# A change to a kernel

A Trainium2 kernel in Tile. Each change is traced through the code before it is run; then its result is given, and at the end why.

## The inputs

From the reference program:

~~~python
D_MODEL = 1024
BATCH = 1
SEQ = 2048
DEPTH = 1
D_MIX = D_MODEL
S5_WIDTH = D_MIX // 4
S5_GROUP = 16
S5_GROUPS = S5_WIDTH // S5_GROUP
S5_STATE = 64
S5_MIN_DECAY = 1e-4
GLA_WIDTH = D_MIX // 2
GLA_HEADS = 4
GLA_DV = GLA_WIDTH // GLA_HEADS
GLA_DK = GLA_DV // 2
GLA_KEY_WIDTH = GLA_HEADS * GLA_DK
GLA_GATE_RANK = 16
GLA_TAU = 16.0
GLA_CHUNK = 64
LRU_WIDTH = D_MIX - S5_WIDTH - GLA_WIDTH
LRU_BLOCKS = 8
LRU_BLOCK = LRU_WIDTH // LRU_BLOCKS
LRU_CONV = 4
LRU_C = 8.0
D_FF = 4 * D_MODEL
DEEPNORM_ALPHA = (2 * DEPTH) ** 0.25
DEEPNORM_BETA = (8 * DEPTH) ** -0.25
LN_EPS = 1e-5
RMS_EPS = 1e-6
SPLIT_SIZES = (S5_WIDTH, GLA_KEY_WIDTH, GLA_KEY_WIDTH, GLA_WIDTH, GLA_WIDTH,
               GLA_GATE_RANK, LRU_WIDTH, LRU_WIDTH)
D_IN = sum(SPLIT_SIZES)
kernel_name = 'hymba_style_s5_gla_rglru_deepnorm'
_first_inputs = setup_inputs
_narrow_inputs = setup_inputs
~~~

The reference program's inputs, by name, type and shape:

~~~text
x: float32 [1, 2048, 1024]
ln_in_g: float32 [1024]
ln_in_b: float32 [1024]
w_in: float32 [1, 1024, 2320]
s5_lambda_re: float32 [1, 16, 64]
s5_lambda_im: float32 [1, 16, 64]
s5_log_dt: float32 [1, 16]
s5_b_re: float32 [1, 16, 64, 16]
s5_b_im: float32 [1, 16, 64, 16]
s5_c_re: float32 [1, 16, 16, 64]
s5_c_im: float32 [1, 16, 16, 64]
s5_d: float32 [1, 256]
s5_w_glu: float32 [1, 256, 256]
gla_w_gate_up: float32 [1, 16, 256]
gla_b_gate: float32 [1, 256]
gla_norm_g: float32 [1, 128]
lru_conv_w: float32 [1, 4, 256]
lru_conv_b: float32 [1, 256]
lru_w_r: float32 [1, 8, 32, 32]
lru_b_r: float32 [1, 256]
lru_w_i: float32 [1, 8, 32, 32]
lru_b_i: float32 [1, 256]
lru_lambda: float32 [1, 256]
w_out: float32 [1, 1024, 1024]
ln1_g: float32 [1, 1024]
ln1_b: float32 [1, 1024]
mlp_w1: float32 [1, 1024, 4096]
mlp_w2: float32 [1, 4096, 1024]
ln2_g: float32 [1, 1024]
ln2_b: float32 [1, 1024]
~~~

## The kernel

This version passes the check below. Parts that the changes do not touch are left out, as marked.

~~~python
import math
from contextlib import ExitStack
import concourse.bass as bass
import concourse.tile as tile
from concourse import mybir
from concourse.masks import make_identity
from concourse._compat import with_exitstack
F32 = mybir.dt.float32
F32R = mybir.dt.float32r
I32 = mybir.dt.int32
AF = mybir.ActivationFunctionType
ALU = mybir.AluOpType
P = 128
SEQ = 2048
D = 1024
KD = D // P
DFF = 4096
ALPHA = 2.0 ** 0.25
LN_EPS = 1e-5
RMS_EPS = 1e-6
TAU_INV = 1.0 / 16.0
BLK = 512
NBLK = SEQ // BLK
C_U, C_Q, C_K, C_V, C_R, C_GZ, C_LX, C_LG = 0, 256, 512, 768, 1280, 1792, 1808, 2064
NCH = SEQ // 8
# ... lines 26 to 33 left out
):
    nc = tc.nc
    V, S, G, T = nc.vector, nc.scalar, nc.gpsimd, nc.tensor
    PSUM = bass.MemoryType.PSUM
    xf = x[0]
    of = out[0]
    w_in_v = w_in[0].rearrange("(k p) c -> p k c", p=P)
    w1_v = mlp_w1[0].rearrange("(k p) f -> p k f", p=P)
    def load(dst, src):
        nc.sync.dma_start(dst, src)
    def store(dst, src):
        nc.sync.dma_start(dst, src)
    def gload(dst, src):
        nc.gpsimd.dma_start(dst, src)
    gstore = gload
    const = ctx.enter_context(tc.tile_pool(name="const", bufs=1))
    dram = ctx.enter_context(tc.tile_pool(name="dram", bufs=1, space=bass.MemoryType.DRAM))
    actp = ctx.enter_context(tc.tile_pool(name="actp", bufs=1))
    wp = ctx.enter_context(tc.tile_pool(name="wp", bufs=4))
    rowp = ctx.enter_context(tc.tile_pool(name="rowp", bufs=2))
    wst = ctx.enter_context(tc.tile_pool(name="wst", bufs=2))
    gbp = ctx.enter_context(tc.tile_pool(name="gbp", bufs=2))
    smallp = ctx.enter_context(tc.tile_pool(name="smallp", bufs=4))
    psp = ctx.enter_context(tc.tile_pool(name="psp", bufs=1, space=PSUM))
    PS_BUFS = {"mm": 3, "tp": 1, "gla": 2, "s5": 1, "lru": 1}
    def psum(tag, shape, nm):
        return psp.tile(shape, F32, tag=tag, name=nm, bufs=PS_BUFS[tag])
    ring = ["mm", "gla", "mm", "s5", "mm", "gla", "lru"]
    ring_at = [0]
    def psum_any(shape, nm):
        ring_at[0] = (ring_at[0] + 1) % len(ring)
        return psum(ring[ring_at[0]], shape, nm)
    h_d = dram.tile([SEQ, D], F32, name="h_d")
    mix_d = dram.tile([KD, P, SEQ], F32, name="mix_d")
    u_d = dram.tile([SEQ, 256], F32, name="u_d")
    y_d = dram.tile([SEQ, 256], F32, name="y_d")
    s5w_d = dram.tile([P, 16, 5, P], F32, name="s5w_d")
    tab_d = dram.tile([P, 16, 2, NCH + 1], F32, name="tab_d")
    ident = const.tile([P, P], F32, name="ident")
    make_identity(nc, ident)
    cst = const.tile([P, 8], F32, name="cst")
    for i, v in enumerate((1.0, -0.5, -1.0, 0.5)):
        G.memset(cst[:, i:i + 1], v)
    one_c, mhalf_c, mone_c, half_c = (cst[:, i:i + 1] for i in range(4))
    act = actp.tile([P, 2, KD, 2, BLK], F32R, name="act")
    def f(ap):
        return ap.bitcast(F32)
    def split(pair, src):
        S.activation(pair[:, 0], src, AF.Copy)
        V.tensor_tensor(pair[:, 1], src, f(pair[:, 0]), op=ALU.subtract)
    def ln_gb(g_ap, b_ap, nm):
        g_t = gbp.tile([P, D], F32, tag="gb", name=f"g_{nm}")
        b_t = gbp.tile([P, D], F32, tag="gb", name=f"b_{nm}")
        load(g_t, g_ap.partition_broadcast(P))
        load(b_t, b_ap.partition_broadcast(P))
        return g_t, b_t
    def ln_row(r, gb, nm):
        st = smallp.tile([P, 2, 6], F32, tag="lnst", name=f"st_{nm}")
        for c in range(2):
            V.bn_stats(st[:, c, :], r[:, c * 512:(c + 1) * 512])
        mv = smallp.tile([P, 2], F32, tag="lnmv", name=f"mv_{nm}")
        V.bn_aggr(mv, st)
        rs = smallp.tile([P, 2], F32, tag="lnrs", name=f"rs_{nm}")
        V.tensor_scalar(rs[:, 0:1], mv[:, 1:2], LN_EPS, None, op0=ALU.add)
        G.tensor_tensor(rs[:, 1:2], rs[:, 0:1], mhalf_c, op=ALU.pow)
        V.scalar_tensor_tensor(r, r, mv[:, 0:1], gb[0], op0=ALU.subtract, op1=ALU.mult)
        V.scalar_tensor_tensor(r, r, rs[:, 1:2], gb[1], op0=ALU.mult, op1=ALU.add)
    def rows_to_act(r, half, t, nm):
        for kh in range(2):
            tp = psum("tp", [P, 4, P], f"tp_{nm}_{kh}")
            for j in range(4):
                k = 4 * kh + j
                T.transpose(tp[:, j, :], r[:, k * P:(k + 1) * P], ident)
            hi = act[:, half, 4 * kh:4 * kh + 4, 0, t * P:(t + 1) * P]
            lo = act[:, half, 4 * kh:4 * kh + 4, 1, t * P:(t + 1) * P]
            S.activation(hi, tp, AF.Copy)
            V.tensor_tensor(lo, tp, f(hi), op=ALU.subtract)
    def col2(ap, nm):
        t = const.tile([P, 2], F32, name=nm)
        load(t, ap.rearrange("(c p) -> p c", p=P))
        return t
    gb_in = ln_gb(ln_in_g, ln_in_b, "in")
    def fill_act(b):
        for t in range(4):
            tok = b * BLK + t * P
            r = rowp.tile([P, D], F32, tag="row", name=f"xr_{b}_{t}")
            load(r, xf[tok:tok + P, :])
            ln_row(r, gb_in, f"in{b}_{t}")
            store(h_d[tok:tok + P, :], r)
            rows_to_act(r, b % 2, t, f"h{b}_{t}")
    def unit(shape, srcs, nm):
        st = wst.tile([P] + shape, F32, tag="wst", name=f"st_{nm}")
        for ix, src in srcs:
            load(st[ix], src)
        pr = wp.tile([P, 2] + shape, F32R, tag="w", name=f"w_{nm}")
        split(pr, st)
        return pr
    ALL = slice(None)
    def unit_in(c0, w, k0=0, nk=KD, nm="w", c1=None, w1n=0):
        srcs = [((ALL, ALL, slice(0, w)), w_in_v[:, k0:k0 + nk, c0:c0 + w])]
        if w1n:
            srcs.append(((ALL, ALL, slice(w, w + w1n)), w_in_v[:, k0:k0 + nk, c1:c1 + w1n]))
        return unit([nk, w + w1n], srcs, nm)
    def lru_params():
        pr = {}
        pr["cb"] = col2(lru_conv_b[0], "lcb")
        pr["br"] = col2(lru_b_r[0], "lbr")
        pr["bi"] = col2(lru_b_i[0], "lbi")
        cw = const.tile([P, 2, 4], F32, name="lcw")
        for ct in range(2):
            for j in range(4):
                load(cw[:, ct, j:j + 1], lru_conv_w[0][j, ct * P:(ct + 1) * P].rearrange("(p o) -> p o", o=1))
        pr["cw"] = cw
        bd = const.tile([P, 2, 2, P], F32, name="lbd")
        V.memset(bd, 0.0)
        for wi, w in enumerate((lru_w_r, lru_w_i)):
            for blk in range(8):
                ct, q = divmod(blk, 4)
                load(bd[32 * q:32 * q + 32, ct, wi, 32 * q:32 * q + 32], w[0][blk])
        pr["bd"] = bd
        lam = col2(lru_lambda[0], "llam")
        e = const.tile([P, 2], F32, name="lru_e")
        w_ = const.tile([P, 8], F32, name="lru_w")
        V.tensor_scalar(w_[:, 0:2], lam, -1.0, None, op0=ALU.mult)
        V.tensor_tensor(w_[:, 2:4], lam, w_[:, 0:2], op=ALU.min)
        exp_acc(e, w_[:, 2:4], const, "lru", (P, 2))
        V.tensor_scalar(w_[:, 4:6], e, 2.0, None, op0=ALU.add)
        V.reciprocal(w_[:, 4:6], w_[:, 4:6])
        V.tensor_tensor(w_[:, 4:6], w_[:, 4:6], e, op=ALU.mult)
        z = w_[:, 4:6]
        V.tensor_tensor(w_[:, 6:8], z, z, op=ALU.mult)
        z2 = w_[:, 6:8]
        q_ = const.tile([P, 2], F32, name="lru_q")
        cf = [2.0 / (2 * i + 1) for i in range(8)]
        V.tensor_scalar(q_, z2, cf[7], None, op0=ALU.mult)
        for i in range(6, 0, -1):
            V.scalar_tensor_tensor(q_, q_, cf[i], z2, op0=ALU.add, op1=ALU.mult)
        V.scalar_tensor_tensor(q_, q_, cf[0], z, op0=ALU.add, op1=ALU.mult)
        c4 = const.tile([P, 2], F32, name="lru_c4")
        V.tensor_scalar(w_[:, 0:2], w_[:, 0:2], 0.0, None, op0=ALU.max)
        V.tensor_tensor(c4, q_, w_[:, 0:2], op=ALU.add)
        V.tensor_scalar(c4, c4, 4.0, None, op0=ALU.mult)
        pr["c4"] = c4
        c8n = const.tile([P, 2], F32, name="lru_c8n")
        V.tensor_scalar(c8n, c4, -2.0, None, op0=ALU.mult)
        pr["c8n"] = c8n
        carry = const.tile([P, 2], F32, name="lru_carry")
        V.memset(carry, 0.0)
        pr["carry"] = carry
        return pr
    MAGIC = 12582912.0
    def exp_acc(dst, src, pool, nm, shape):
        a = [pool.tile(list(shape), F32, name=f"ea{i}_{nm}") for i in range(4)]
        ni = pool.tile(list(shape), I32, name=f"eai_{nm}")
        xc, n, r, p = a
        V.tensor_scalar(xc, src, -88.0, 88.3, op0=ALU.max, op1=ALU.min)
        V.tensor_scalar(n, xc, 1.0 / math.log(2.0), MAGIC, op0=ALU.mult, op1=ALU.add)
        V.tensor_scalar(n, n, MAGIC, None, op0=ALU.subtract)
# ... lines 192 to 196 left out
        V.tensor_scalar(ni, n, 127.0, 8388608.0, op0=ALU.add, op1=ALU.mult)
        V.tensor_scalar(p, p, 1.0, None, op0=ALU.add)
        V.tensor_tensor(dst, p, ni.bitcast(F32), op=ALU.mult)
    def gla_params():
        pr = {}
        bg = const.tile([P, 2], F32, name="gbg")
        load(bg, gla_b_gate[0].rearrange("(c p) -> p c", p=P))
        pr["bg"] = bg
        ng = const.tile([P, 1], F32, name="gng")
        load(ng, gla_norm_g[0].rearrange("(p o) -> p o", o=1))
        pr["ng"] = ng
        wgu = const.tile([16, 256], F32, name="wgu")
        load(wgu, gla_w_gate_up[0])
        pr["wgu"] = wgu
        cm = const.tile([P, 4, 64], F32, name="cmask")
# ... lines 212 to 214 left out
        mk = const.tile([P, 1, 1, 64], I32, name="mk")
        mf = const.tile([P, 64], F32, name="mf")
# ... lines 217 to 222 left out
        lz = const.tile([P, 4, 2, 64], F32, name="lz")
        scb = const.tile([P, 2, 2, P], F32, name="scb")
        kz = const.tile([P, 2, 2, P], F32, name="kz")
# ... lines 226 to 231 left out
    s5["rho"] = const.tile([P, 16], F32, name="s5rho")
    s5["carry"] = const.tile([P, 16], F32, name="s5carry")
    s5["apr"] = const.tile([P, 16, 9], F32, name="s5apr")
    s5["api"] = const.tile([P, 16, 9], F32, name="s5api")
    s5["bb1"] = None
    def dup_load(dst, src_pg):
        load(dst[0:64], src_pg)
        load(dst[64:128], src_pg)
    def s5_setup1(pool):
        def t16(nm):
            return pool.tile([P, 16], F32, name=f"s5_{nm}")
        def TT(o_, a, b, op):
            V.tensor_tensor(o_, a, b, op=op)
# ... lines 245 to 250 left out
        lrdt, th, mag = t16("lrdt"), t16("th"), t16("mag")
# ... lines 252 to 257 left out
        V.tensor_scalar(n, n, MAGIC, None, op0=ALU.subtract)
# ... lines 259 to 265 left out
        V.scalar_tensor_tensor(sp, sp, 1.0, r, op0=ALU.add, op1=ALU.mult)
# ... lines 267 to 269 left out
        V.tensor_scalar(cp, cp, 1.0, None, op0=ALU.add)
        ni = pool.tile([P, 16], I32, name="s5_ni")
        b0 = pool.tile([P, 16], I32, name="s5_b0")
        b1 = pool.tile([P, 16], I32, name="s5_b1")
# ... lines 274 to 276 left out
        V.tensor_scalar(b0, ni, 1, None, op0=ALU.bitwise_and)
# ... lines 278 to 281 left out
        V.tensor_scalar(b1, ni, 2, None, op0=ALU.bitwise_and)
# ... lines 283 to 285 left out
        V.tensor_scalar(n, n, 1.0, None, op0=ALU.add)
        V.tensor_copy(ni, n)
        V.tensor_scalar(b1, ni, 2, None, op0=ALU.bitwise_and)
# ... lines 289 to 312 left out
        fr, fi, den, am1 = t16("fr"), t16("fi"), t16("den"), t16("am1")
# ... lines 314 to 317 left out
        V.tensor_scalar(am1, ar, 1.0, None, op0=ALU.subtract)
# ... lines 319 to 327 left out
        b_1 = pool.tile([P, 16, 16], F32, name="s5_b1t")
        b_2 = pool.tile([P, 16, 16], F32, name="s5_b2t")
        tb = pool.tile([P, 16, 16], F32, name="s5_tb")
# ... lines 331 to 347 left out
        for hf in range(2):
            for o_, (a, b) in ((c1p, (s5_c_re, s5_c_im)), (c2p, (s5_c_im, s5_c_re))):
                ct_ = pool.tile([P, P], F32, tag="s5_cst", name="s5_cst")
# ... lines 351 to 357 left out
        lb = pool.tile([P, 16, 2, 17], F32, name="s5_lb")
        la = pool.tile([P, 16, 2, 17], F32, name="s5_la")
        wp_ = pool.tile([P, 16, 2, 8], F32, name="s5_wp")
        wq_ = pool.tile([P, 16, 2, 8], F32, name="s5_wq")
        def square(oc, os, ic, is_):
            TT(t1, ic, ic, ALU.mult)
            TT(t2, is_, is_, ALU.mult)
            TT(z, ic, is_, ALU.mult)
            TT(oc, t1, t2, ALU.subtract)
            V.tensor_scalar(os, z, 2.0, None, op0=ALU.mult)
        for _ in range(3):
            square(cs, sn, cs, sn)
        for lst in (lb, la):
# ... lines 371 to 375 left out
            while m < 16:
                src = lst[:, :, :, 1:m + 1]
                cm = lst[:, :, 0:1, m:m + 1].to_broadcast([P, 16, 2, m])
                sm = lst[:, :, 1:2, m:m + 1].to_broadcast([P, 16, 2, m])
                TT(wp_[:, :, :, 0:m], src, cm, ALU.mult)
                TT(wq_[:, :, :, 0:m], src, sm, ALU.mult)
                TT(lst[:, :, 0, m + 1:2 * m + 1], wp_[:, :, 0, 0:m], wq_[:, :, 1, 0:m], ALU.subtract)
                TT(lst[:, :, 1, m + 1:2 * m + 1], wp_[:, :, 1, 0:m], wq_[:, :, 0, 0:m], ALU.add)
                m *= 2
            if lst is lb:
                V.tensor_copy(cs, lb[:, :, 0, 16])
                V.tensor_copy(sn, lb[:, :, 1, 16])
            yield
        for g in range(16):
            tb4 = pool.tile([P, 2, NCH + 1], F32, tag="s5_tab", name="s5_tab")
            p_ = pool.tile([P, 16, 16], F32, tag="s5_p", name="s5_p")
            q_ = pool.tile([P, 16, 16], F32, tag="s5_q", name="s5_q")
            shp = [P, 16, 16]
            bc = lb[:, g, 0, 0:16].unsqueeze(1).to_broadcast(shp)
            bs = lb[:, g, 1, 0:16].unsqueeze(1).to_broadcast(shp)
            ac = la[:, g, 0, 0:16].unsqueeze(2).to_broadcast(shp)
            as_ = la[:, g, 1, 0:16].unsqueeze(2).to_broadcast(shp)
            oc = tb4[:, 0, 0:NCH].rearrange("p (a b) -> p a b", b=16)
            os = tb4[:, 1, 0:NCH].rearrange("p (a b) -> p a b", b=16)
            G.tensor_tensor(p_, ac, bc, op=ALU.mult)
            G.tensor_tensor(q_, as_, bs, op=ALU.mult)
            G.tensor_tensor(oc, p_, q_, op=ALU.subtract)
            G.tensor_tensor(p_, ac, bs, op=ALU.mult)
            G.tensor_tensor(q_, as_, bc, op=ALU.mult)
            V.scalar_tensor_tensor(os, p_, -1.0, q_, op0=ALU.mult, op1=ALU.subtract)
            V.tensor_copy(tb4[:, 0, NCH:NCH + 1], la[:, g, 0, 16:17])
            V.tensor_scalar(tb4[:, 1, NCH:NCH + 1], la[:, g, 1, 16:17], -1.0, None, op0=ALU.mult)
            store(tab_d[:, g], tb4)
            if g % 2 == 1:
                yield
    def s5_setup2(pool):
        def TT(o_, a, b, op):
            V.tensor_tensor(o_, a, b, op=op)
        bb1, bb2, c1p, c2p = s5["bb1"], s5["bb2"], s5["c1p"], s5["c2p"]
        apr, api = s5["apr"], s5["api"]
        dsk = pool.tile([16, 16], F32, name="s5_dsk")
        load(dsk, s5_d[0].rearrange("(g c) -> c g", c=16))
        aps = pool.tile([P, 16, 9], F32, name="s5_aps")
        V.tensor_copy(aps, api)
        V.tensor_scalar(aps[0:64], aps[0:64], -1.0, None, op0=ALU.mult)
        for bt in range(8):
            gs = slice(2 * bt, 2 * bt + 2)
            w5 = pool.tile([P, 2, 5, P], F32, tag="s5_w5", name="s5_w5", bufs=2)
            xa = pool.tile([P, 2, 8, 16], F32, tag="s5_xa", name="s5_xa")
            xb = pool.tile([P, 2, 9, 16], F32, tag="s5_xb", name="s5_xb")
            o1 = pool.tile([P, 2, 9, 16], F32, tag="s5_o1", name="s5_o1")
# ... lines 427 to 436 left out
            xr = pool.tile([P, 2, 8, 16], F32, tag="s5_xr", name="s5_xr")
# ... lines 438 to 461 left out
            for j in range(2):
                g = 2 * bt + j
                T.matmul(tps[:, j, :], bb1[:, g, :], o1[:, j, 0:8].rearrange("p d c -> p (d c)"),
                         start=True, stop=True)
            tf = pool.tile([16, 2, P], F32, tag="s5_tf", name="s5_tf")
            V.tensor_copy(tf, tps)
# ... lines 468 to 472 left out
            for i in range(8):
                load(w5[16 * i:16 * i + 16, :, 2, 16 * i:P], tf[:, :, 0:P - 16 * i])
            store(s5w_d[:, gs], w5)
            yield
    gla = {}
    lru = {}
    def lru_unit(b, ct, xl, lg):
        pr = lru["p"]
        for s in range(2):
            o = 256 * s
            nm = f"{b}_{ct}_{s}"
            xc = lru["pool"].tile([P, 256], F32, tag="l_xc", name=f"xc_{nm}")
            V.tensor_scalar(xc, xl[:, o + 3:o + 259], pr["cw"][:, ct, 3:4], pr["cb"][:, ct:ct + 1],
                            op0=ALU.mult, op1=ALU.add)
            for j in range(3):
                V.scalar_tensor_tensor(xc, xl[:, o + j:o + j + 256], pr["cw"][:, ct, j:j + 1], xc,
                                       op0=ALU.mult, op1=ALU.add)
            ps = psum("lru", [P, 2, 256], f"lps_{nm}")
            for wi in range(2):
                T.matmul(ps[:, wi, :], pr["bd"][:, ct, wi, :], xc, start=True, stop=True)
            rt = lru["pool"].tile([P, 256], F32, tag="l_r", name=f"lr_{nm}")
            gi = lru["pool"].tile([P, 256], F32, tag="l_gi", name=f"lgi_{nm}")
            pt = lru["pool"].tile([P, 256], F32, tag="l_p", name=f"lp_{nm}")
            S.activation(rt, ps[:, 0, :], AF.Sigmoid, bias=pr["br"][:, ct:ct + 1])
            S.activation(gi, ps[:, 1, :], AF.Sigmoid, bias=pr["bi"][:, ct:ct + 1])
            S.activation(pt, rt, AF.Exp, scale=pr["c8n"][:, ct:ct + 1])
            S.activation(rt, rt, AF.Tanh, scale=pr["c4"][:, ct:ct + 1])
            V.tensor_tensor(xc, xc, gi, op=ALU.mult)
            S.activation(gi, rt, AF.Sqrt)
            V.scalar_tensor_tensor(rt, pt, 1.0, rt, op0=ALU.add, op1=ALU.mult)
            V.scalar_tensor_tensor(xc, pt, 1.0, xc, op0=ALU.add, op1=ALU.mult)
            V.tensor_scalar(rt, rt, -1.0, 1.0, op0=ALU.mult, op1=ALU.add)
            V.tensor_tensor(xc, xc, gi, op=ALU.mult)
            V.tensor_tensor_scan(gi, rt, xc, pr["carry"][:, ct:ct + 1], op0=ALU.mult, op1=ALU.add)
            V.tensor_copy(pr["carry"][:, ct:ct + 1], gi[:, 255:256])
            V.tensor_tensor(gi, gi, lg[:, o:o + 256], op=ALU.mult)
            tok = b * BLK + o
            gstore(mix_d[6 + ct][:, tok:tok + 256], gi)
    def gla_unit(b, hp, s, q, k, v, gzT, sr, st):
        pr = gla["p"]
        pool = gla["pool"]
        o = 256 * s
        nm = f"{b}_{hp}_{s}"
        pg = psum("gla", [P, 256], f"pg_{nm}")
        T.matmul(pg, pr["wgu"][:, hp * P:hp * P + P], gzT[0:16, o:o + 256], start=True, stop=True)
        a_ = pool.tile([P, 256], F32, tag="g_a", name=f"ga_{nm}")
        b_ = pool.tile([P, 256], F32, tag="g_b", name=f"gb_{nm}")
        c_ = pool.tile([P, 256], F32, tag="g_c", name=f"gc_{nm}")
        d_ = pool.tile([P, 256], F32, tag="g_d", name=f"gd_{nm}")
        bg = pr["bg"][:, hp:hp + 1]
        warm = smallp.tile([P, 1], F32, tag="g_warm", name=f"warm_{nm}")
        S.activation(c_, pg, AF.Abs, bias=bg)
        S.activation(warm, one_c, AF.Ln)
        V.tensor_scalar(b_, pg, bg, 0.0, op0=ALU.add, op1=ALU.min)
        S.activation(c_, c_, AF.Exp, scale=-1.0)
        S.activation(c_, c_, AF.Ln, bias=one_c)
        V.tensor_tensor(b_, b_, c_, op=ALU.subtract)
        V.tensor_tensor_scan(a_, pr["cm"].rearrange("p c i -> p (c i)"), b_, 0.0, op0=ALU.mult, op1=ALU.add)
        av = a_.rearrange("p (c i) -> p c i", i=64)
        S.activation(c_, a_, AF.Exp, scale=TAU_INV)
        S.activation(d_, a_, AF.Exp, scale=-TAU_INV)
        V.tensor_tensor(b_.rearrange("p (c i) -> p c i", i=64), av[:, :, 63:64].to_broadcast([P, 4, 64]), av,
                        op=ALU.subtract)
        S.activation(b_, b_, AF.Exp, scale=TAU_INV)
        dec = smallp.tile([P, 4], F32, tag="g_dec", name=f"dec_{nm}")
        S.activation(dec, av[:, :, 63], AF.Exp, scale=TAU_INV)
        lz = pr["lz"]
        for h in range(2):
            rows = slice(64 * h, 64 * h + 64)
            V.tensor_tensor(lz[rows, :, h, :], q[rows, o:o + 256].rearrange("p (c i) -> p c i", i=64),
                            c_[rows].rearrange("p (c i) -> p c i", i=64), op=ALU.mult)
        V.tensor_tensor(d_, d_, k[:, o:o + 256], op=ALU.mult)
        V.tensor_tensor(b_, b_, k[:, o:o + 256], op=ALU.mult)
        ps = psum("gla", [P, 2, 2, 64], f"gps_{nm}")
# ... lines 547 to 566 left out
        for c in range(4):
            states.append(st)
            ns = pool.tile([P, P], F32, tag=f"g_s", name=f"gs_{nm}_{c}", bufs=6)
# ... lines 570 to 584 left out
        ss = smallp.tile([P, 4], F32, tag="g_ss", name=f"ss_{nm}")
        on = pool.tile([P, 2, 2, P], F32, tag="g_on", name=f"on_{nm}")
# ... lines 587 to 590 left out
        G.tensor_tensor(ss, ss, mhalf_c.to_broadcast([P, 4]), op=ALU.pow)
# ... lines 592 to 597 left out
        mo = pool.tile([P, 2, 256], F32, tag="g_mo", name=f"mo_{nm}")
        tok = b * BLK + o
# ... lines 600 to 604 left out
    def s5_batch(sb, bt):
        pool = s5["pool"]
        nm = f"{sb}_{bt}"
        t0 = sb * 1024
        k0 = sb * P
        w5 = pool.tile([P, 2, 5, P], F32, tag="s_w5", name=f"w5_{nm}", bufs=2)
        gload(w5, s5w_d[:, 2 * bt:2 * bt + 2])
        tb = pool.tile([P, 2, 2, P + 1], F32, tag="s_tab", name=f"tab_{nm}", bufs=2)
        gload(tb, tab_d[:, 2 * bt:2 * bt + 2, :, k0:k0 + P + 1])
        uk = pool.tile([P, 8, 32], F32, tag="s_u", name=f"uk_{nm}", bufs=2)
        gload(uk, u_d[t0:t0 + 1024, 32 * bt:32 * bt + 32].rearrange("(k j) c -> k j c", j=8))
        ug = pool.tile([P, 2, 8, 16], F32, tag="s_ug", name=f"ug_{nm}")
        S.activation(ug.rearrange("k g j c -> k j g c"), uk.rearrange("k j (g c) -> k j g c", c=16), AF.Copy)
        tp = psum("s5", [P, 2, P], f"utp_{nm}")
        for j in range(2):
            T.transpose(tp[:, j, :], ug[:, j].rearrange("k j c -> k (j c)"), ident)
        uT = pool.tile([P, 2, P], F32, tag="s_uT", name=f"uT_{nm}")
        S.activation(uT, tp, AF.Copy)
        ps = psum("s5", [P, 2, 2, P], f"sw_{nm}")
# ... lines 624 to 626 left out
        m1 = pool.tile([P, 2, P], F32, tag="s_m1", name=f"m1_{nm}")
        m2 = pool.tile([P, 2, P], F32, tag="s_m2", name=f"m2_{nm}")
        gt = pool.tile([P, 2, P + 1], F32, tag="s_g", name=f"gt_{nm}")
        V.tensor_tensor(m1, ps[:, 0], tb[:, :, 0, 1:P + 1], op=ALU.mult)
        V.tensor_tensor(m2, ps[:, 1], tb[:, :, 1, 1:P + 1], op=ALU.mult)
        V.tensor_tensor(m1, m1, m2, op=ALU.add)
# ... lines 633 to 641 left out
        py = psum("s5", [P, 2, P], f"py_{nm}")
# ... lines 643 to 646 left out
        yk = pool.tile([P, 8, 2, 16], F32, tag="s_yk", name=f"yk_{nm}")
# ... lines 648 to 651 left out
    def s5_glu(sb, q):
        pool = s5["pool"]
        if True:
# ... lines 655 to 657 left out
            for t in range(2):
                yr = pool.tile([P, 256], F32, tag="s_ug", name=f"yr_{nm}")
# ... lines 660 to 662 left out
            yT = pool.tile([P, 2, 256], F32, tag="s_yT", name=f"yT_{nm}")
# ... lines 664 to 669 left out
            sg = pool.tile([P, 2, 256], F32, tag="s_sg", name=f"sg_{nm}")
            S.activation(sg, ps, AF.Sigmoid)
            V.tensor_tensor(sg, sg, yT, op=ALU.mult)
            for ct in range(2):
                gstore(mix_d[ct][:, tok:tok + 256], sg[:, ct, :])
    def mm3(ps, lhs, rhs, first, last):
        T.matmul(ps, lhs[0], rhs[0], start=first, stop=False)
        T.matmul(ps, lhs[0], rhs[1], start=False, stop=False)
        T.matmul(ps, lhs[1], rhs[0], start=False, stop=last)
    def proj_T(units, half, nm):
        ps = psum("mm", [P, BLK], f"pz_{nm}")
        i = 0
        for un, k0, nk in units:
            for k in range(nk):
                mm3(ps, (un[:, 0, k, :], un[:, 1, k, :]),
                    (act[:, half, k0 + k, 0, :], act[:, half, k0 + k, 1, :]), i == 0, i == KD - 1)
                i += 1
        return ps
    def proj_rows(units, half, t, n, nm):
        ps = psum("mm", [P, n], f"pr_{nm}")
        i = 0
        tk = slice(t * P, t * P + P)
        for un, k0, nk in units:
            for k in range(nk):
                mm3(ps, (act[:, half, k0 + k, 0, tk], act[:, half, k0 + k, 1, tk]),
                    (un[:, 0, k, :], un[:, 1, k, :]), i == 0, i == KD - 1)
                i += 1
        return ps
    zpool = tc.tile_pool(name="glap", bufs=1)
    gpool = zpool.__enter__()
    lpool_cm = tc.tile_pool(name="lrup", bufs=1)
# ... lines 701 to 706 left out
    wglu = const.tile([P, 2, 256], F32, name="wglu")
    load(wglu, s5_w_glu[0].rearrange("(h p) c -> p h c", p=P))
    s5["wglu"] = wglu
    def s5_work():
        with tc.tile_pool(name="s5su0", bufs=1) as su0:
            for nm in ("bb1", "bb2", "c1p", "c2p"):
                s5[nm] = su0.tile([P, 16, 16], F32, name=f"s5{nm}")
            with tc.tile_pool(name="s5su1", bufs=1) as su1:
                yield from s5_setup1(su1)
            with tc.tile_pool(name="s5su2", bufs=1) as su2:
                yield from s5_setup2(su2)
        with tc.tile_pool(name="s5p", bufs=1) as s5["pool"]:
# ... lines 719 to 727 left out
    s5_gen = s5_work()
    def background(n=1):
        for _ in range(n):
            next(s5_gen, None)
# ... lines 732 to 734 left out
    def evac_lx(b, ct, ps):
        xl = lpool.tile([P, BLK + 3], F32, tag="l_x", name=f"xl_{b}_{ct}", bufs=1)
        if b == 0:
            V.memset(xl[:, 0:3], 0.0)
        else:
            V.tensor_copy(xl[:, 0:3], lru_halo[ct])
        S.activation(xl[:, 3:BLK + 3], ps, AF.Copy)
        ha = smallp.tile([P, 3], F32, tag=f"l_halo{ct}", name=f"halo_{b}_{ct}", bufs=2)
        V.tensor_copy(ha, xl[:, BLK:BLK + 3])
        lru_halo[ct] = ha
        return xl
    def col_lru(sb, ct):
        ux = unit_in(C_LX + ct * P, P, nm=f"lx{ct}_{sb}")
        ug = unit_in(C_LG + ct * P, P, nm=f"lg{ct}_{sb}")
        def do(half):
            b = 2 * sb + half
            xl = evac_lx(b, ct, proj_T([(ux, 0, KD)], half, f"lx{ct}_{b}"))
            pg = proj_T([(ug, 0, KD)], half, f"lg{ct}_{b}")
            lg = lpool.tile([P, BLK], F32, tag="l_g", name=f"lg_{b}_{ct}")
            S.activation(lg, pg, AF.Gelu_apprx_tanh)
            lru_unit(b, ct, xl, lg)
        return do
    def col_v(sb, hp):
        c0 = C_V + 256 * hp
        if hp == 0:
            units = [(unit_in(c0, 256, k0, nk, f"v0_{sb}_{k0}", C_GZ, 16), k0, nk)
                     for k0, nk in ((0, 3), (3, 3), (6, 2))]
        else:
            units = [(unit_in(c0, 256, k0, 4, f"v1_{sb}_{k0}"), k0, 4) for k0 in (0, 4)]
        def do(half):
            b = 2 * sb + half
            v = gpool.tile([P, 4, 256], F32, tag="g_v", name=f"v_{b}_{hp}", bufs=2)
            z["v", b, hp] = v
            if hp == 0:
                gr = gpool.tile([P, 4, 16], F32, tag="g_gr", name=f"gr_{b}")
                gzp = psum("gla", [16, BLK], f"gzp_{b}")
            for t in range(4):
                ps = proj_rows(units, half, t, 272 if hp == 0 else 256, f"v{hp}_{b}_{t}")
                S.activation(v[:, t, :], ps[:, 0:256], AF.Copy)
                if hp == 0:
                    S.activation(gr[:, t, :], ps[:, 256:272], AF.Copy)
            if hp == 0:
                for t in range(4):
                    T.transpose(gzp[:, t * P:t * P + P], gr[:, t, :], ident)
                gzT = gpool.tile([16, BLK], F32, tag="g_gz", name=f"gzT_{b}", bufs=2)
                S.activation(gzT, gzp, AF.Copy)
                z["gz", b] = gzT
        return do
    def col_qk(sb, hp):
        uq = unit_in(C_Q + hp * P, P, nm=f"q{hp}_{sb}")
        uk = unit_in(C_K + hp * P, P, nm=f"k{hp}_{sb}")
        def do(half):
            b = 2 * sb + half
            for nm, un, sc in (("q", uq, 0.125), ("k", uk, 1.0)):
                ps = proj_T([(un, 0, KD)], half, f"{nm}{hp}_{b}")
                t = gpool.tile([P, BLK], F32, tag=f"g_{nm}", name=f"{nm}_{b}_{hp}", bufs=2)
                S.activation(t, ps, AF.Copy, scale=sc)
                z[nm, b, hp] = t
        return do
    def col_r(sb, hp):
        us = [unit_in(C_R + (2 * hp + h) * P, P, nm=f"r{2 * hp + h}_{sb}") for h in range(2)]
        def do(half):
            b = 2 * sb + half
            sr = []
            for h in range(2):
                ps = proj_T([(us[h], 0, KD)], half, f"r{2 * hp + h}_{b}")
                t = gpool.tile([P, BLK], F32, tag="g_sr", name=f"sr_{b}_{hp}_{h}", bufs=2)
                S.activation(t, ps, AF.Silu)
                sr.append(t)
            for s in range(2):
                gstate[hp] = gla_unit(b, hp, s, z["q", b, hp], z["k", b, hp], z["v", b, hp], z["gz", b], sr,
                                      gstate[hp])
                background()
        return do
    def col_u(sb):
        units = [(unit_in(C_U, 256, k0, 4, f"u_{sb}_{k0}"), k0, 4) for k0 in (0, 4)]
        def do(half):
            b = 2 * sb + half
            for t in range(4):
                ps = proj_rows(units, half, t, 256, f"u_{b}_{t}")
                ur = smallp.tile([P, 256], F32, tag="u_row", name=f"ur_{b}_{t}", bufs=2)
                S.activation(ur, ps, AF.Copy)
                tok = b * BLK + t * P
                gstore(u_d[tok:tok + P, :], ur)
            if half == 1:
                z["u", sb] = True
        return do
    def group(sb, cols, between=None):
        for half in range(2):
            for do in cols:
                do(half)
                background(nbg[sb])
            if between is not None:
                between(half)
    nbg = (2, 1)
    g0 = [col_qk(0, 0), col_u(0)]
    fill_act(1)
    for sb in range(2):
        group(sb, g0 if sb == 0 else [col_qk(sb, 0), col_u(sb)])
        group(sb, [col_v(sb, 0)])
        group(sb, [col_r(sb, 0)])
        group(sb, [col_v(sb, 1)])
        group(sb, [col_qk(sb, 1)])
        group(sb, [col_r(sb, 1)])
        group(sb, [col_lru(sb, 0), col_lru(sb, 1)], (lambda half: fill_act(2 + half)) if sb == 0 else None)
    for _ in s5_gen:
# ... lines 841 to 843 left out
    accp = ctx.enter_context(tc.tile_pool(name="accp", bufs=8))
    hidp = ctx.enter_context(tc.tile_pool(name="hidp", bufs=6))
    accs = {}
    def load_mix(b):
        half = b % 2
        for k in range(0, KD, 2):
            st = wst.tile([P, 2, BLK], F32, tag="wst", name=f"mx_{b}_{k}")
            load(st, mix_d[k:k + 2, :, b * BLK:(b + 1) * BLK].rearrange("k p t -> p k t"))
            S.activation(act[:, half, k:k + 2, 0, :], st, AF.Copy)
            V.tensor_tensor(act[:, half, k:k + 2, 1, :], st, f(act[:, half, k:k + 2, 0, :]), op=ALU.subtract)
    def out_proj(b, gb):
        half = b % 2
        rws = []
        for t in range(4):
            r = accp.tile([P, D], F32, tag="acc", name=f"acc_{b}_{t}")
            tok = b * BLK + t * P
            load(r, h_d[tok:tok + P, :])
            rws.append(r)
        for dh in range(2):
            ds_ = slice(dh * 512, dh * 512 + 512)
            pss = [psum_any([P, 512], f"po_{b}_{dh}_{t}") for t in range(4)]
            for kk in range(4):
                un = unit([2, 512], [((ALL,), w_out[0][kk * 256:(kk + 1) * 256, ds_].rearrange(
                    "(k p) d -> p k d", p=P))], f"wo_{b}_{dh}_{kk}")
                for k2 in range(2):
                    k = 2 * kk + k2
                    for t in range(4):
                        tk = slice(t * P, t * P + P)
                        mm3(pss[t], (act[:, half, k, 0, tk], act[:, half, k, 1, tk]),
                            (un[:, 0, k2, :], un[:, 1, k2, :]), k == 0, k == KD - 1)
            for t in range(4):
                V.scalar_tensor_tensor(rws[t][:, ds_], rws[t][:, ds_], ALPHA, pss[t], op0=ALU.mult, op1=ALU.add)
        for t in range(4):
            ln_row(rws[t], gb, f"ln1_{b}_{t}")
        accs[b] = rws
    def h1_to_act(b):
        for t in range(4):
            rows_to_act(accs[b][t], b % 2, t, f"h1T{b}_{t}")
    FB = 256
    NFB = DFF // FB
    def mlp(sb, at_end):
        gb2 = None
        for fb in range(NFB):
            hid = {}
            w1u = []
            for fi in range(2):
                c0 = fb * FB + fi * P
                w1u.append(unit([KD, P], [((ALL,), w1_v[:, :, c0:c0 + P])], f"w1_{sb}_{fb}_{fi}"))
            for th in range(2):
                for fi in range(2):
                    ps = psum_any([P, BLK], f"ph_{sb}_{fb}_{th}_{fi}")
                    for k in range(KD):
                        mm3(ps, (w1u[fi][:, 0, k, :], w1u[fi][:, 1, k, :]),
                            (act[:, th, k, 0, :], act[:, th, k, 1, :]), k == 0, k == KD - 1)
                    hd = hidp.tile([P, 2, BLK], F32R, tag="hid", name=f"hid_{sb}_{fb}_{th}_{fi}")
                    rl = hidp.tile([P, BLK], F32, tag="rl", name=f"rl_{sb}_{fb}_{th}_{fi}", bufs=2)
                    S.activation(rl, ps, AF.Relu)
                    S.activation(hd[:, 0], rl, AF.Square)
                    V.tensor_tensor(rl, rl, rl, op=ALU.mult)
                    V.tensor_tensor(hd[:, 1], rl, f(hd[:, 0]), op=ALU.subtract)
                    hid[th, fi] = hd
                if fb == 0 and th == 0:
                    h1_to_act(2 * sb + 1)
            if fb == 0:
                gb2 = ln_gb(ln2_g[0], ln2_b[0], f"ln2_{sb}")
            w2u = []
            for fi in range(2):
                r0 = fb * FB + fi * P
                w2u.append(unit([D], [((ALL,), mlp_w2[0][r0:r0 + P, :])], f"w2_{sb}_{fb}_{fi}"))
            if fb == NFB - 1:
                at_end()
            for t in range(8):
                th, tt = divmod(t, 4)
                acc = accs[2 * sb + th][tt]
                tk = slice(tt * P, tt * P + P)
                for dh in range(2):
                    ds_ = slice(dh * 512, dh * 512 + 512)
                    ps = psum_any([P, 512], f"pf_{sb}_{fb}_{t}_{dh}")
                    for fi in range(2):
                        hd = hid[th, fi]
                        mm3(ps, (hd[:, 0, tk], hd[:, 1, tk]), (w2u[fi][:, 0, ds_], w2u[fi][:, 1, ds_]),
                            fi == 0, fi == 1)
                    if fb == 0:
                        V.scalar_tensor_tensor(acc[:, ds_], acc[:, ds_], ALPHA, ps, op0=ALU.mult, op1=ALU.add)
                    else:
                        V.tensor_tensor(acc[:, ds_], acc[:, ds_], ps, op=ALU.add)
                if fb == NFB - 1:
                    tok = sb * 1024 + t * P
                    ln_row(acc, gb2, f"ln2_{sb}_{t}")
                    store(of[tok:tok + P, :], acc)
    load_mix(0)
    load_mix(1)
# ... lines 936 to 939 left out
    def next_mix():
        load_mix(2)
        load_mix(3)
# ... lines 943 to 948 left out
_INS = ['x', 'ln_in_g', 'ln_in_b', 'w_in', 's5_lambda_re', 's5_lambda_im', 's5_log_dt',
# ... lines 950 to 953 left out
_OUTS = [((1, 2048, 1024), 'float32')]
def kernel(**inputs):
# ... lines 956 to 962 left out
    for name in _INS:
        a = _np.ascontiguousarray(inputs[name])
        arrays[f"in_{name}_dram"] = a
        args.append(nc.dram_tensor(f"in_{name}_dram", a.shape, _mybir.dt.from_np(a.dtype), kind="ExternalInput").ap())
    for i, (shape, dtype) in enumerate(_OUTS):
        dt = _mybir.dt.from_np(_np.dtype(dtype))
        args.append(nc.dram_tensor(f"out_{i}_dram", shape, dt, kind="ExternalOutput").ap())
# ... lines 970 to 975 left out
~~~

## The check

Each version is built for the chip and then run in the instruction-level simulator with its race detector on. The run must end, and the outputs must be finite and agree with the reference within bounds. A version can fail by a data race, a semaphore race, a deadlock, NaN or inf, wrong values, a read of memory that it has not written, or a refusal by the build. The simulator fills memory that was never written with NaN and refuses most reads of bytes that still belong to an earlier tile. Tile gives a tile its slot at its first write; tiles of one tag take their slots in the order in which the code first writes them, while other ready work may be reordered; a deadlock over slots is found when the kernel is built. The race detector takes semaphore waits and drains, with what follows from them, as order. Queue order serves between TensorE's matmuls and transposes, except in the row-tile case below; on another engine it does not order a compute instruction's write after an earlier compute instruction's read, whatever the distance. It also counts as data races, when nothing orders them, two engines on one PSUM bank and 32-partition quadrant, reads included; two matmuls from different row tiles of one tiling mode into one bank and quadrant; and two Pool instructions in which different Q7 cores both read or both write the same 16 partitions, the cores being counted from each operand's start partition. A wait on an engine's compute instruction covers its earlier compute instructions. Most reads of SBUF or PSUM bytes last written under another tensor's name are refused, padding included.

## Change 1, to the kernel above

~~~diff
--- before.py
+++ after.py
@@ -49,7 +49,7 @@
     const = ctx.enter_context(tc.tile_pool(name="const", bufs=1))
     dram = ctx.enter_context(tc.tile_pool(name="dram", bufs=1, space=bass.MemoryType.DRAM))
     actp = ctx.enter_context(tc.tile_pool(name="actp", bufs=1))
-    wp = ctx.enter_context(tc.tile_pool(name="wp", bufs=4))
+    wp = ctx.enter_context(tc.tile_pool(name="wp", bufs=7))
     rowp = ctx.enter_context(tc.tile_pool(name="rowp", bufs=2))
     wst = ctx.enter_context(tc.tile_pool(name="wst", bufs=2))
     gbp = ctx.enter_context(tc.tile_pool(name="gbp", bufs=2))
@@ -129,11 +129,16 @@
         split(pr, st)
         return pr
     ALL = slice(None)
-    def unit_in(c0, w, k0=0, nk=KD, nm="w", c1=None, w1n=0):
-        srcs = [((ALL, ALL, slice(0, w)), w_in_v[:, k0:k0 + nk, c0:c0 + w])]
-        if w1n:
-            srcs.append(((ALL, ALL, slice(w, w + w1n)), w_in_v[:, k0:k0 + nk, c1:c1 + w1n]))
-        return unit([nk, w + w1n], srcs, nm)
+    def units_k(view, c0, w, nm, nk, c1=None, w1n=0):
+        res = []
+        for k0 in range(0, KD, nk):
+            srcs = [((ALL, ALL, slice(0, w)), view[:, k0:k0 + nk, c0:c0 + w])]
+            if w1n:
+                srcs.append(((ALL, ALL, slice(w, w + w1n)), view[:, k0:k0 + nk, c1:c1 + w1n]))
+            res.append((unit([nk, w + w1n], srcs, f"{nm}_{k0}"), k0, nk))
+        return res
+    def unit_in(c0, w, nm="w", **kw):
+        return units_k(w_in_v, c0, w, nm, 512 // w, **kw)
     def lru_params():
         pr = {}
         pr["cb"] = col2(lru_conv_b[0], "lcb")
@@ -386,6 +391,8 @@
                 V.tensor_copy(cs, lb[:, :, 0, 16])
                 V.tensor_copy(sn, lb[:, :, 1, 16])
             yield
+        lan = pool.tile([P, 16, 2, 17], F32, name="s5_lan")
+        V.tensor_scalar(lan, la, -1.0, None, op0=ALU.mult)
         for g in range(16):
             tb4 = pool.tile([P, 2, NCH + 1], F32, tag="s5_tab", name="s5_tab")
             p_ = pool.tile([P, 16, 16], F32, tag="s5_p", name="s5_p")
@@ -393,18 +400,18 @@
             shp = [P, 16, 16]
             bc = lb[:, g, 0, 0:16].unsqueeze(1).to_broadcast(shp)
             bs = lb[:, g, 1, 0:16].unsqueeze(1).to_broadcast(shp)
-            ac = la[:, g, 0, 0:16].unsqueeze(2).to_broadcast(shp)
-            as_ = la[:, g, 1, 0:16].unsqueeze(2).to_broadcast(shp)
+            ac, as_, acn, asn = (t_[:, g, c_, 0:16].unsqueeze(2).to_broadcast(shp)
+                                 for t_ in (la, lan) for c_ in range(2))
             oc = tb4[:, 0, 0:NCH].rearrange("p (a b) -> p a b", b=16)
             os = tb4[:, 1, 0:NCH].rearrange("p (a b) -> p a b", b=16)
             G.tensor_tensor(p_, ac, bc, op=ALU.mult)
-            G.tensor_tensor(q_, as_, bs, op=ALU.mult)
-            G.tensor_tensor(oc, p_, q_, op=ALU.subtract)
-            G.tensor_tensor(p_, ac, bs, op=ALU.mult)
-            G.tensor_tensor(q_, as_, bc, op=ALU.mult)
-            V.scalar_tensor_tensor(os, p_, -1.0, q_, op0=ALU.mult, op1=ALU.subtract)
-            V.tensor_copy(tb4[:, 0, NCH:NCH + 1], la[:, g, 0, 16:17])
-            V.tensor_scalar(tb4[:, 1, NCH:NCH + 1], la[:, g, 1, 16:17], -1.0, None, op0=ALU.mult)
+            G.tensor_tensor(q_, asn, bs, op=ALU.mult)
+            G.tensor_tensor(oc, p_, q_, op=ALU.add)
+            G.tensor_tensor(p_, acn, bs, op=ALU.mult)
+            G.tensor_tensor(q_, asn, bc, op=ALU.mult)
+            G.tensor_tensor(os, p_, q_, op=ALU.add)
+            G.tensor_scalar(tb4[:, 0, NCH:NCH + 1], la[:, g, 0, 16:17], 1.0, None, op0=ALU.mult)
+            G.tensor_scalar(tb4[:, 1, NCH:NCH + 1], lan[:, g, 1, 16:17], 1.0, None, op0=ALU.mult)
             store(tab_d[:, g], tb4)
             if g % 2 == 1:
                 yield
@@ -478,23 +485,24 @@
     lru = {}
     def lru_unit(b, ct, xl, lg):
         pr = lru["p"]
-        for s in range(2):
-            o = 256 * s
-            nm = f"{b}_{ct}_{s}"
-            xc = lru["pool"].tile([P, 256], F32, tag="l_xc", name=f"xc_{nm}")
-            V.tensor_scalar(xc, xl[:, o + 3:o + 259], pr["cw"][:, ct, 3:4], pr["cb"][:, ct:ct + 1],
+        if True:
+            o = 0
+            nm = f"{b}_{ct}"
+            xc = lru["pool"].tile([P, BLK], F32, tag="l_xc", name=f"xc_{nm}")
+            V.tensor_scalar(xc, xl[:, o + 3:o + 3 + BLK], pr["cw"][:, ct, 3:4], pr["cb"][:, ct:ct + 1],
                             op0=ALU.mult, op1=ALU.add)
             for j in range(3):
-                V.scalar_tensor_tensor(xc, xl[:, o + j:o + j + 256], pr["cw"][:, ct, j:j + 1], xc,
+                V.scalar_tensor_tensor(xc, xl[:, o + j:o + j + BLK], pr["cw"][:, ct, j:j + 1], xc,
                                        op0=ALU.mult, op1=ALU.add)
-            ps = psum("lru", [P, 2, 256], f"lps_{nm}")
+            ps = []
             for wi in range(2):
-                T.matmul(ps[:, wi, :], pr["bd"][:, ct, wi, :], xc, start=True, stop=True)
-            rt = lru["pool"].tile([P, 256], F32, tag="l_r", name=f"lr_{nm}")
-            gi = lru["pool"].tile([P, 256], F32, tag="l_gi", name=f"lgi_{nm}")
-            pt = lru["pool"].tile([P, 256], F32, tag="l_p", name=f"lp_{nm}")
-            S.activation(rt, ps[:, 0, :], AF.Sigmoid, bias=pr["br"][:, ct:ct + 1])
-            S.activation(gi, ps[:, 1, :], AF.Sigmoid, bias=pr["bi"][:, ct:ct + 1])
+                ps.append(psum("lru", [P, BLK], f"lps_{nm}_{wi}"))
+                T.matmul(ps[wi], pr["bd"][:, ct, wi, :], xc, start=True, stop=True)
+            rt = lru["pool"].tile([P, BLK], F32, tag="l_r", name=f"lr_{nm}")
+            gi = lru["pool"].tile([P, BLK], F32, tag="l_gi", name=f"lgi_{nm}")
+            pt = lru["pool"].tile([P, BLK], F32, tag="l_p", name=f"lp_{nm}")
+            S.activation(rt, ps[0], AF.Sigmoid, bias=pr["br"][:, ct:ct + 1])
+            S.activation(gi, ps[1], AF.Sigmoid, bias=pr["bi"][:, ct:ct + 1])
             S.activation(pt, rt, AF.Exp, scale=pr["c8n"][:, ct:ct + 1])
             S.activation(rt, rt, AF.Tanh, scale=pr["c4"][:, ct:ct + 1])
             V.tensor_tensor(xc, xc, gi, op=ALU.mult)
@@ -504,10 +512,10 @@
             V.tensor_scalar(rt, rt, -1.0, 1.0, op0=ALU.mult, op1=ALU.add)
             V.tensor_tensor(xc, xc, gi, op=ALU.mult)
             V.tensor_tensor_scan(gi, rt, xc, pr["carry"][:, ct:ct + 1], op0=ALU.mult, op1=ALU.add)
-            V.tensor_copy(pr["carry"][:, ct:ct + 1], gi[:, 255:256])
-            V.tensor_tensor(gi, gi, lg[:, o:o + 256], op=ALU.mult)
+            V.tensor_copy(pr["carry"][:, ct:ct + 1], gi[:, BLK - 1:BLK])
+            V.tensor_tensor(gi, gi, lg, op=ALU.mult)
             tok = b * BLK + o
-            gstore(mix_d[6 + ct][:, tok:tok + 256], gi)
+            gstore(mix_d[6 + ct][:, tok:tok + BLK], gi)
     def gla_unit(b, hp, s, q, k, v, gzT, sr, st):
         pr = gla["p"]
         pool = gla["pool"]
@@ -522,7 +530,7 @@
         bg = pr["bg"][:, hp:hp + 1]
         warm = smallp.tile([P, 1], F32, tag="g_warm", name=f"warm_{nm}")
         S.activation(c_, pg, AF.Abs, bias=bg)
-        S.activation(warm, one_c, AF.Ln)
+        S.activation(warm, c_[:, 0:1], AF.Ln, bias=one_c)
         V.tensor_scalar(b_, pg, bg, 0.0, op0=ALU.add, op1=ALU.min)
         S.activation(c_, c_, AF.Exp, scale=-1.0)
         S.activation(c_, c_, AF.Ln, bias=one_c)
@@ -748,19 +756,16 @@
         ug = unit_in(C_LG + ct * P, P, nm=f"lg{ct}_{sb}")
         def do(half):
             b = 2 * sb + half
-            xl = evac_lx(b, ct, proj_T([(ux, 0, KD)], half, f"lx{ct}_{b}"))
-            pg = proj_T([(ug, 0, KD)], half, f"lg{ct}_{b}")
+            xl = evac_lx(b, ct, proj_T(ux, half, f"lx{ct}_{b}"))
+            pg = proj_T(ug, half, f"lg{ct}_{b}")
             lg = lpool.tile([P, BLK], F32, tag="l_g", name=f"lg_{b}_{ct}")
             S.activation(lg, pg, AF.Gelu_apprx_tanh)
             lru_unit(b, ct, xl, lg)
         return do
     def col_v(sb, hp):
         c0 = C_V + 256 * hp
-        if hp == 0:
-            units = [(unit_in(c0, 256, k0, nk, f"v0_{sb}_{k0}", C_GZ, 16), k0, nk)
-                     for k0, nk in ((0, 3), (3, 3), (6, 2))]
-        else:
-            units = [(unit_in(c0, 256, k0, 4, f"v1_{sb}_{k0}"), k0, 4) for k0 in (0, 4)]
+        kw = dict(c1=C_GZ, w1n=16) if hp == 0 else {}
+        units = unit_in(c0, 256, nm=f"v{hp}_{sb}", **kw)
         def do(half):
             b = 2 * sb + half
             v = gpool.tile([P, 4, 256], F32, tag="g_v", name=f"v_{b}_{hp}", bufs=2)
@@ -786,7 +791,7 @@
         def do(half):
             b = 2 * sb + half
             for nm, un, sc in (("q", uq, 0.125), ("k", uk, 1.0)):
-                ps = proj_T([(un, 0, KD)], half, f"{nm}{hp}_{b}")
+                ps = proj_T(un, half, f"{nm}{hp}_{b}")
                 t = gpool.tile([P, BLK], F32, tag=f"g_{nm}", name=f"{nm}_{b}_{hp}", bufs=2)
                 S.activation(t, ps, AF.Copy, scale=sc)
                 z[nm, b, hp] = t
@@ -797,7 +802,7 @@
             b = 2 * sb + half
             sr = []
             for h in range(2):
-                ps = proj_T([(us[h], 0, KD)], half, f"r{2 * hp + h}_{b}")
+                ps = proj_T(us[h], half, f"r{2 * hp + h}_{b}")
                 t = gpool.tile([P, BLK], F32, tag="g_sr", name=f"sr_{b}_{hp}_{h}", bufs=2)
                 S.activation(t, ps, AF.Silu)
                 sr.append(t)
@@ -807,7 +812,7 @@
                 background()
         return do
     def col_u(sb):
-        units = [(unit_in(C_U, 256, k0, 4, f"u_{sb}_{k0}"), k0, 4) for k0 in (0, 4)]
+        units = unit_in(C_U, 256, nm=f"u_{sb}")
         def do(half):
             b = 2 * sb + half
             for t in range(4):
@@ -846,11 +851,11 @@
     accs = {}
     def load_mix(b):
         half = b % 2
-        for k in range(0, KD, 2):
-            st = wst.tile([P, 2, BLK], F32, tag="wst", name=f"mx_{b}_{k}")
-            load(st, mix_d[k:k + 2, :, b * BLK:(b + 1) * BLK].rearrange("k p t -> p k t"))
-            S.activation(act[:, half, k:k + 2, 0, :], st, AF.Copy)
-            V.tensor_tensor(act[:, half, k:k + 2, 1, :], st, f(act[:, half, k:k + 2, 0, :]), op=ALU.subtract)
+        for k in range(KD):
+            st = wst.tile([P, BLK], F32, tag="wst", name=f"mx_{b}_{k}")
+            load(st, mix_d[k][:, b * BLK:(b + 1) * BLK])
+            S.activation(act[:, half, k, 0, :], st, AF.Copy)
+            V.tensor_tensor(act[:, half, k, 1, :], st, f(act[:, half, k, 0, :]), op=ALU.subtract)
     def out_proj(b, gb):
         half = b % 2
         rws = []
@@ -862,15 +867,12 @@
         for dh in range(2):
             ds_ = slice(dh * 512, dh * 512 + 512)
             pss = [psum_any([P, 512], f"po_{b}_{dh}_{t}") for t in range(4)]
-            for kk in range(4):
-                un = unit([2, 512], [((ALL,), w_out[0][kk * 256:(kk + 1) * 256, ds_].rearrange(
-                    "(k p) d -> p k d", p=P))], f"wo_{b}_{dh}_{kk}")
-                for k2 in range(2):
-                    k = 2 * kk + k2
+            for k in range(KD):
+                    un = unit([512], [((ALL,), w_out[0][k * P:(k + 1) * P, ds_])], f"wo_{b}_{dh}_{k}")
                     for t in range(4):
                         tk = slice(t * P, t * P + P)
                         mm3(pss[t], (act[:, half, k, 0, tk], act[:, half, k, 1, tk]),
-                            (un[:, 0, k2, :], un[:, 1, k2, :]), k == 0, k == KD - 1)
+                            (un[:, 0], un[:, 1]), k == 0, k == KD - 1)
             for t in range(4):
                 V.scalar_tensor_tensor(rws[t][:, ds_], rws[t][:, ds_], ALPHA, pss[t], op0=ALU.mult, op1=ALU.add)
         for t in range(4):
@@ -888,13 +890,15 @@
             w1u = []
             for fi in range(2):
                 c0 = fb * FB + fi * P
-                w1u.append(unit([KD, P], [((ALL,), w1_v[:, :, c0:c0 + P])], f"w1_{sb}_{fb}_{fi}"))
+                w1u.append(units_k(w1_v, c0, P, f"w1_{sb}_{fb}_{fi}", 4))
             for th in range(2):
                 for fi in range(2):
                     ps = psum_any([P, BLK], f"ph_{sb}_{fb}_{th}_{fi}")
-                    for k in range(KD):
-                        mm3(ps, (w1u[fi][:, 0, k, :], w1u[fi][:, 1, k, :]),
-                            (act[:, th, k, 0, :], act[:, th, k, 1, :]), k == 0, k == KD - 1)
+                    for un, k0, nk in w1u[fi]:
+                        for kk in range(nk):
+                            k = k0 + kk
+                            mm3(ps, (un[:, 0, kk, :], un[:, 1, kk, :]),
+                                (act[:, th, k, 0, :], act[:, th, k, 1, :]), k == 0, k == KD - 1)
                     hd = hidp.tile([P, 2, BLK], F32R, tag="hid", name=f"hid_{sb}_{fb}_{th}_{fi}")
                     rl = hidp.tile([P, BLK], F32, tag="rl", name=f"rl_{sb}_{fb}_{th}_{fi}", bufs=2)
                     S.activation(rl, ps, AF.Relu)
@@ -909,7 +913,8 @@
             w2u = []
             for fi in range(2):
                 r0 = fb * FB + fi * P
-                w2u.append(unit([D], [((ALL,), mlp_w2[0][r0:r0 + P, :])], f"w2_{sb}_{fb}_{fi}"))
+                w2u.append([unit([512], [((ALL,), mlp_w2[0][r0:r0 + P, 512 * dh:512 * dh + 512])],
+                                 f"w2_{sb}_{fb}_{fi}_{dh}") for dh in range(2)])
             if fb == NFB - 1:
                 at_end()
             for t in range(8):
@@ -921,7 +926,7 @@
                     ps = psum_any([P, 512], f"pf_{sb}_{fb}_{t}_{dh}")
                     for fi in range(2):
                         hd = hid[th, fi]
-                        mm3(ps, (hd[:, 0, tk], hd[:, 1, tk]), (w2u[fi][:, 0, ds_], w2u[fi][:, 1, ds_]),
+                        mm3(ps, (hd[:, 0, tk], hd[:, 1, tk]), (w2u[fi][dh][:, 0], w2u[fi][dh][:, 1]),
                             fi == 0, fi == 1)
                     if fb == 0:
                         V.scalar_tensor_tensor(acc[:, ds_], acc[:, ds_], ALPHA, ps, op0=ALU.mult, op1=ALU.add)
~~~

### Trace

1. Hunks in order.
- Pool `wp` goes from `bufs=4` to `bufs=7`; its only tag is `"w"`.
- `unit_in` now returns a list of `(tile, k0, nk)` from `units_k`, with `nk = 512 // w`. Tags are `"wst"` and `"w"`.
- `s5_setup1`: new tile `s5_lan`, table arithmetic on Pool with negated factors, and two edge columns moved to Pool.
- `lru_unit`: one pass over 512 columns, with two PSUM tiles of tag `lru` in turn.
- `gla_unit`: `warm` reads `c_[:, 0:1]` with bias `one_c`.
- `col_lru`, `col_v`, `col_qk`, `col_r`, `col_u`: they pass the lists on.
- `load_mix`: one k per staging tile.
- `out_proj`: one `[512]` unit per k.
- `mlp`: w1 becomes 2 units per `fi`, and w2 becomes 2 units per `fi`.

2. Calls and shapes of `units_k`. `unit_in(C_Q + hp * P, P, nm=...)` gives nk = 512 // 128 = 4, so k0 = 0, 4: 2 tiles of `[P, 2, 4, 128]`. `unit_in(C_U, 256, ...)` gives nk = 2, so k0 = 0, 2, 4, 6: 4 tiles of `[P, 2, 2, 256]`. With `w1n=16` a tile is `[P, 2, 2, 272]`, 4 of them. `proj_T` iterates `for un, k0, nk in units`, which matches the list. Its count `i` runs 0 to 7, and `i == KD - 1` closes the group. In `proj_rows` four tiles of nk = 2 also make 8. Indices are right.

3. How many `"w"` tiles live at once in the old code? In the first group `col_qk` made `uq` and `uk`, one tile each, and `col_u` made 2, so 4 against `bufs=4`. That fits exactly.

4. How many now? `g0 = [col_qk(0, 0), col_u(0)]` builds both closures before `group`. `col_qk` makes q_0, q_4, k_0, k_4; `col_u` makes u_0, u_2, u_4, u_6. That is 8 tiles, while the pool has 7 slots. Slots go in code order of first write, which is `S.activation(pair[:, 0], src, AF.Copy)` in `split`. The first seven take all slots, and u_6 needs one released.

5. When is any of the seven released? `group` runs `for half in range(2): for do in cols: do(half)`. So q_0's last reader is the q projection of half 1, and the same holds for q_4, k_0 and k_4 in half 1, and for u_0, u_2, u_4 in the half 1 row projections. No tile among the seven has its last read in half 0.

6. Could the scheduler run the half 1 q projection early, without u_6? That would free q_0 and q_4. The operands could allow it: `act` half 1 is filled by `fill_act(1)` before the loop. The PSUM tag `mm` has 3 slots, and its tiles are first written in code order: pz_q half 0, pz_k half 0, pr_u t = 0, 1, 2, 3 of half 0, then pz_q half 1. Suppose the first two have been evacuated. pr_u t=0, t=1 and t=2 can take the three slots, since their first matmuls need only u_0. None can finish: matmuls i = 6, 7 read u_6, which has no slot. So `S.activation(ur, ps, AF.Copy)` cannot run for t=0, and its bank is not released. pr_u t=3 then has no slot, and pz_q half 1 comes after it in the same tag.

7. The cycle: u_6 waits for a release among the seven; each of these waits for a half 1 projection; each half 1 projection needs an `mm` tile behind pr_u t=3; pr_u t=3 waits for pr_u t=0, 1 or 2; these wait for u_6. Reordering elsewhere does not open it, and the background work uses neither tag in the printed lines. Left-out lines 732 to 734 stand before `evac_lx` and cannot release these tiles. The group `[col_lru(0, 0), col_lru(0, 1)]` also has 2 + 2 + 2 + 2 = 8 tiles, with its `lru_unit` calls between, and would have the same excess.

8. Remaining groups: `col_v`, `col_r` and the second `col_qk` each hold 4 tiles, below 7. In `mlp`, w1u holds 4 and w2u 4, but the w1 tiles are last read before any w2 read, so w2's fourth tile gets the slot of a finished w1 tile. `out_proj` uses each unit within its own k. These do not stall.

9. Space. `"w"` was 4 × 8192 = 32768 B and is now 7 × 2·544·4 = 7 × 4352 = 30464 B. `"wst"` falls from 2 × 4096 to 2 × 2176. `lru_unit`'s four working tags grow by 1024 B each, 4096 in all, and `s5_lan` is 16·2·17·4 = 2176 B. The net is 4096 + 2176 − 2304 − 3840 = +128 B. Growth is small.

10. The Pool arithmetic. oc = ac·bc + (−as)·bs, the old difference. os = (−ac)·bs + (−as)·bc, which is the old −p − q. The last column of part 1 is `lan`, already negated. All operands are SBUF, which Pool may use. `la` is fully built in the `for lst in (lb, la)` loop before `lan` reads it, as far as printed lines show.

11. `lru_unit` PSUM: `[P, BLK]` F32 is 2048 B, one bank. The second matmul's tile needs the first released, and `S.activation(rt, ps[0], ...)` does not depend on the second, so it can release it. The carry is taken from `gi[:, BLK - 1:BLK]` after the scan, the right column. `warm` reads `c_` after Abs wrote it, and Ln(|x| + 1) is finite. `load_mix` covers k = 0..7. These close.

12. Weighing: the values and spaces traced hold, but the first group needs 8 live `"w"` tiles in 7 slots, and the order of `mm` tiles closes the only way out. This is met on every schedule, when the build allocates slots. The forecast is a deadlock found while building.

Verdict before the run: it deadlocks (chance of passing: 3 in 100).

### Result

The version deadlocked.

~~~text
DeadlockException: Deadlock detected!
Tile xl_0_1_3837 (needed by I-3838, InstMemset from kernel.py::746) is waiting for a slot of tag 'l_x' of pool 'lrup' (bufs=1); all of that tag's slots are held by xl_0_0_3754.
Tile w_u_0_6_360 (needed by I-361, InstActivation from kernel.py::82) is waiting for a slot of tag 'w' of pool 'wp' (bufs=7); all of that tag's slots are held by w_k0_0_0_335, w_k0_0_4_340, w_q0_0_0_325, w_q0_0_4_330, w_u_0_0_345, w_u_0_2_350, w_u_0_4_355.
Tile pr_u_0_3_718 (needed by I-719, InstMatmult from kernel.py::684) is waiting for a slot of tag 'mm' of pool 'psp' (bufs=3); all of that tag's slots are held by pr_u_0_0_634, pr_u_0_1_662, pr_u_0_2_690.
Tile st_v0_0_2_1113 (needed by I-1114, InstDMACopy from kernel.py::43) is waiting for a slot of tag 'wst' of pool 'wst' (bufs=2); all of that tag's slots are held by st_u_0_6_358, st_v0_0_0_1107.
Tile g_ln1a_7050 (needed by I-7052, InstDMACopy from kernel.py::43) is waiting for a slot of tag 'gb' of pool 'gbp' (bufs=2); all of that tag's slots are held by b_in_99, g_in_98.
Tile xr_2_2_3949 (needed by I-3950, InstDMACopy from kernel.py::43) is waiting for a slot of tag 'row' of pool 'rowp' (bufs=2); all of that tag's slots are held by xr_2_0_3895, xr_2_1_3922.
Tile tp_h2_0_1_3915 (needed by I-3916, InstMatmult from kernel.py::106) is waiting for a slot of tag 'tp' of pool 'psp' (bufs=1); all of that tag's slots are held by tp_h2_0_0_3908.
Tile gt_0_1_2825 (needed by I-2829, InstTensorCopy from kernel.py::642) is waiting for a slot of tag 's_g' of pool 's5p' (bufs=1); all of that tag's slots are held by gt_0_0_2711.
Tile w5_0_2_2845 (needed by I-2846, InstDMACopy from kernel.py::47) is waiting for a slot of tag 's_w5' of pool 's5p' (bufs=2); all of that tag's slots are held by w5_0_0_2691, w5_0_1_2805.
Tile tab_0_2_2847 (needed by I-2848, InstDMACopy from kernel.py::47) is waiting for a slot of tag 's_tab' of pool 's5p' (bufs=2); all of that tag's slots are held by tab_0_0_2693, tab_0_1_2807.
[cut]
~~~

## Trying a fix

Steps 4 to 7 found it: `w_u_0_6_360` waits on tag 'w' (bufs=7), while `pr_u_0_3_718` waits on 'mm' (bufs=3). Splitting the group leaves four live weight tiles without another slot's space; the equally oversized lru group gets the same split.

~~~diff
--- before.py
+++ after.py
@@ -833,8 +833,9 @@
                 between(half)
     nbg = (2, 1)
-    g0 = [col_qk(0, 0), col_u(0)]
+    g0 = [col_qk(0, 0)]
     fill_act(1)
     for sb in range(2):
-        group(sb, g0 if sb == 0 else [col_qk(sb, 0), col_u(sb)])
+        group(sb, g0 if sb == 0 else [col_qk(sb, 0)])
+        group(sb, [col_u(sb)])
         group(sb, [col_v(sb, 0)])
         group(sb, [col_r(sb, 0)])
@@ -842,5 +843,6 @@
         group(sb, [col_qk(sb, 1)])
         group(sb, [col_r(sb, 1)])
-        group(sb, [col_lru(sb, 0), col_lru(sb, 1)], (lambda half: fill_act(2 + half)) if sb == 0 else None)
+        group(sb, [col_lru(sb, 0)])
+        group(sb, [col_lru(sb, 1)], (lambda half: fill_act(2 + half)) if sb == 0 else None)
     for _ in s5_gen:
         pass
~~~

Both halves of q and k now come before every u projection in the `mm` order, so they can finish and their tiles free room for u_6. The background count stays, and u half 1 is still the fourth step. `fill_act(2)` still follows every reader of `act` half 0. No space is added over change 1, which itself adds about 128 B by step 9. What remains is a space limit or a fault in left-out lines that the deadlock hid; a pass is likely. Chance of passing: 80 in 100.

The patched version passed the check.

The pass confirms that the deadlock is gone; the patched version was not run on a chip. The patch cures the fault for the check and keeps change 1. It gives up building u's tiles before `fill_act(1)` and the alternation of columns by half, and puts `fill_act(2)` after both halves of `col_lru(0, 0)`. The lru split was not run alone, so its need is unproven. Raising `bufs` to 8 would take 4352 B more, which SBUF does not have while the pools `glap`, `lrup` and `s5p` are open (not run).

## Why change 1 failed

The deciding rule is the stated Tile rule that tiles of one tag are first written, and so take their slots, in code order. It holds for the weight tag and for the PSUM tag alike. A later projection can overtake a waiting one only while its tag has a free slot; here three u projections that wait for u_6 hold every `mm` slot, the fourth is next in order, and the half 1 projections come behind it. Before the change the two columns made two tiles each, which just fitted `bufs=4`.

On a chip. The build stops while the instructions are being ordered, so no program exists and nothing reaches a chip.

The trace in hindsight. Steps 4 to 7 decided it and hold: the count of live tiles, the absence of a last read in half 0, and the order of the `mm` tiles. The space sum of step 9 comes out the same when recounted. Step 8's list of the remaining groups leaves out the first group of `sb == 1`, whose `col_qk(1, 0)` and `col_u(1)` also make eight tiles; the patch splits that group too.

Step 7's remark on the `col_lru` group is right as a count of eight, but the result does not show that group to be a deadlock of its own; its `xl_0_1` entry may follow from the first cycle. The patched version splits that group too, so its pass does not decide the question. Step 7's word on lines 732 to 734 rested on left-out lines.

To carry over. When a change splits weight tiles and alters `bufs`, count the tiles of every closure built before the first one runs, and find each tile's last read. If the count exceeds the slots, follow the PSUM tag's first-write order to see whether any releasing read can still be reached.
